# A change to a kernel

A Trainium2 kernel in raw Bass. Each change is traced through the code before it is run; then its result is given, and at the end why.

## The inputs

From the reference program:

~~~python
D_MODEL = 1024
BATCH = 1
SEQ = 512
DEPTH = 1
GRID_W = 64
CTX_LEN = 256
H_RET = 4
RET_DK = 128
RET_DV = 128
RET_W = H_RET * RET_DV
H_GDN = 4
GDN_DK = 128
GDN_DV = 128
GDN_W = H_GDN * GDN_DV
SHORT_CONV = 3
CHUNK = 128
ROPE_BASE = 10000.0
N_STATE = 2 * RET_W + 2 * GDN_W + 4 * H_GDN
N_QUERY = 2 * RET_W + 2 * GDN_W + 2 * D_MODEL
N_IN = N_STATE + N_QUERY
N_EXPERTS = 64
TOP_K = 8
N_GROUPS = 8
TOPK_GROUPS = 4
D_EXPERT = 256
D_SHARED = 256
ROUTED_SCALE = 2.5
EXPERT_BLOCK = 128
EPS = 1e-6
D_MIX = D_MODEL
CONV_CH = D_MIX // 2
CONV_WIDTH = 31
N_HEADS = 8
HEAD_DIM = (D_MIX - CONV_CH) // N_HEADS
ATTN_W = N_HEADS * HEAD_DIM
NA_ROWS = 8
NA_COLS = 16
QB_W = 16
KB_W = 32
N_EXPERTS_2 = 16
D_EXPERT_2 = 2048
EC_FACTOR = 2
N_MOD = 6
NEG_INF = -1e30
W_IN_COLS = 2 * CONV_CH + 3 * ATTN_W
_drawn_inputs = setup_inputs
def setup_inputs(seed=0):
    out = dict(first_inputs(seed))
    for name, value in second_inputs(seed + 1).items():
        if name != "x":
            out[name + "_2"] = value
    return out
def setup_inputs(seed=0):
    import zlib
    import numpy as np
    out = dict(_drawn_inputs(seed))
    spreads = {}
    factors = {'norm_mix_post': 3.65,
     'norm_ffn_post': 5.486,
     'ret_gn_w': 4.362,
     'gdn_norm_w': 4.1,
     'ctx_2': 3.268,
     'b_mod_2': 4.5,
     'norm_mix_g_2': 8.0,
     'conv_b_2': 8.0,
     'conv_ln_g_2': 8.0,
     'conv_ln_b_2': 8.0,
     'rpb_2': 8.0,
     'norm_ffn_g_2': 8.0}
    for name, (base, spread) in spreads.items():
        noise = np.random.default_rng([zlib.crc32(name.encode()), seed]).standard_normal(out[name].shape)
        drawn = base * np.exp(spread * noise) if base else spread * noise
        out[name] = jnp.asarray(drawn.astype(out[name].dtype))
    for name, factor in factors.items():
        out[name] = (out[name] * factor).astype(out[name].dtype)
    return out
~~~

## The kernel

This version passes the check below. Parts that the changes do not touch are left out, as marked.

~~~python
from contextlib import ExitStack
import concourse.bass as bass
import numpy as np
from concourse import mybir
ALU = mybir.AluOpType
ACT = mybir.ActivationFunctionType
F32 = mybir.dt.float32
I32 = mybir.dt.int32
U32 = mybir.dt.uint32
AX = mybir.AxisListType.X
EPS = 1e-6
NX, NC = 4, 2
# ... lines 13 to 54 left out
    cols, at = {}, 0
# ... lines 56 to 61 left out
class Signal:
    def __init__(self, sem, unit):
        self.sem, self.unit, self.n, self.table, self.total = sem, unit, 0, {}, None
    def up(self, *step):
        self.n += self.unit
        assert self.total is None or self.n <= self.table[step], (step, self.n)
        if self.total is None:
            self.table[step] = self.n
        return self.sem, self.unit
    def at(self, *step):
        return self.sem, self.table[step] if self.total is not None else 0
# ... lines 73 to 76 left out
class Signals:
    def __init__(self, nc, ctx):
        self.nc, self.ctx, self.by = nc, ctx, {}
# ... lines 80 to 83 left out
    def dma(self, name):
        return self(name, 16)
# ... lines 86 to 91 left out
class Area:
    def __init__(self, arena, lo, hi):
        self.arena, self.at, self.hi = arena, lo, hi
    def __call__(self, n):
        a = self.at
        self.at += n
        assert self.at <= self.hi, (self.at, self.hi)
        return self.arena[:, a:a + n]
# ... lines 100 to 105 left out
def hs(h):
    return slice(h * 128, (h + 1) * 128)
class Kernel:
    W = 53100
    def __init__(self, nc, ctx, I, out):
        self.nc, self.I, self.out = nc, I, out
        self.S = Signals(nc, ctx)
        self.arena = ctx.enter_context(nc.sbuf_tensor("arena", [128, self.W], F32))
        self.ps = [ctx.enter_context(nc.psum_tensor(f"b{i}", [128, 512], F32)) for i in range(8)]
        cst = Area(self.arena, 0, self.W)
# ... lines 116 to 127 left out
        self.HT = ar(8 * 768).rearrange("p (k n) -> p k n", k=8)
        self.keep1 = ar.at
# ... lines 130 to 138 left out
    def area(self, lo, hi=None):
        return Area(self.arena, lo, hi or self.W)
    def tiny(self, n):
        self.small_at += n
        assert self.small_at <= 1024
        return self.small[:, self.small_at - n:self.small_at]
class Norm:
    def __init__(self, K, name, tiles, bufs, trash, ssc, dstT, banks, shared=True):
        self.shared = shared
        self.K, self.name, self.tiles, self.bufs, self.trash = K, name, tiles, bufs, trash
        self.ssc, self.dstT, self.banks = ssc, dstT, banks
        S = K.S
        self.mm, self.dve, self.act, self.pool = S("norm_mm"), S("norm_dve"), S("norm_act"), S("norm_pool")
# ... lines 152 to 184 left out
    def last(self, half):
        return ("out",) if self.shared or half else ("first",)
# ... lines 187 to 225 left out
        self.K, self.name, self.rows, self.gains, self.banks = K, name, rows, gains, banks
        S = K.S
        self.mm, self.dve, self.act = S("rows_mm"), S("rows_dve"), S("rows_act")
# ... lines 229 to 261 left out
def first_rows(K):
    S, C, I, ps, msb = K.S, K.C, K.I, K.ps, K.msb
    ar = K.area(K.keep1)
# ... lines 265 to 269 left out
    piece = lambda k: ring[k // 3][:, (k % 3) * 2048:(k % 3 + 1) * 2048]
    came_w = [S.dma(f"modw{k}") for k in range(8)]
    came_c, came_c2, came_b, came_const = S.dma("cvec"), S.dma("cvec2"), S.dma("modb"), S.dma("consts")
    came_gain, came_x, came_cx = S.dma("gains"), S.dma("x"), S.dma("cx")
    mm, dve, act_ = S("first_mm"), S("first_dve"), S("first_act")
    rows = Rows(K, "first", [(S1c, 0, "selc", None, 0.0), (A1c, 1, "selc", 0, 1.0),
                             (S1x, 0, "selx", None, 0.0), (A1x, 1, "selx", 0, 1.0)], gains, range(3, 8))
    hb = [ring[0][:, i * 1024:(i + 1) * 1024] for i in range(3)]
    norm = Norm(K, "mix1", [(K.X[:, i, :], A1x, S1x, i * 128) if i < 4 else (cx[:, i - 4, :], A1c, S1c, i * 128)
                            for i in range(6)], hb, ring[1][:, 0:1024], ss, K.HT, range(8), shared=False)
    K.norm1, K.first_mm = norm, mm
    def sp(e):
        e.dma_start(K.scT[0], I["cT"]).then_inc(*came_c.up())
        e.dma_start(K.scT[1], I["cT_2"]).then_inc(*came_c2.up())
        e.dma_start(msb[:, 0, :], I["bmod"][:, 0, :]).then_inc(*came_b.up("first"))
        for k in range(0, 8, 2):
            e.dma_start(piece(k), I["w_mod"][0, k]).then_inc(*came_w[k].up())
        e.dma_start(K.CT, I["consts"]).then_inc(*came_const.up())
        e.dma_start(cx, I["ctx"].rearrange("(t p) d -> p t d", p=128)).then_inc(*came_cx.up("first"))
    def act(e):
        for k in range(1, 8, 2):
            e.dma_start(piece(k), I["w_mod"][0, k]).then_inc(*came_w[k].up())
        e.dma_start(gains, I["gains"][:, 0:1, :]).then_inc(*came_gain.up("first"))
        e.dma_start(K.X, I["x"].rearrange("(t p) d -> p t d", p=128)).then_inc(*came_x.up("first"))
# ... lines 294 to 299 left out
        def ready(e, i):
            if i == 0:
                e.wait_ge(*came_x.at("first"))
                e.wait_ge(*mm.at("rows"))
                e.wait_ge(*dve.at("eps"))
            if i == 4:
                e.wait_ge(*came_cx.at("first"))
        norm.run_act(e, ready)
    def dve_(e):
        e.memset(K.eps, EPS).then_inc(*dve.up("eps"))
        e.wait_ge(*came_b.at("first"))
# ... lines 311 to 314 left out
        e.wait_ge(*came_gain.at("first"))
        for n in range(4):
            rows.take_dve(e, n)
        e.wait_ge(*came_cx.at("first"))
# ... lines 319 to 322 left out
    def pe(e):
        e.wait_ge(*act_.at("silu", 0))
        for k in range(8):
            e.wait_ge(*came_w[k].at())
            quarters = piece(k).rearrange("p (f g y) -> p g f y", f=2, g=4)
            for g in range(4):
                x = e.matmul(ps[0][32 * g:32 * g + 2, :].rearrange("p (f y) -> p f y", f=2), K.scT[0][:, k, :],
                             quarters[:, g], start=(k == 0), stop=(k == 7), skip_group_check=True)
        x.then_inc(*mm.up("rows"))
        e.wait_ge(*came_const.at())
        e.wait_ge(*dve.at("row", 3))
        for n in range(4):
            rows.spread(e, n)
        rows.done(e)
        norm.transposes(e)
    return pe, dve_, act, pool, sp
def projections(K):
    S, C, I, ps, HT = K.S, K.C, K.I, K.ps, K.HT
    ar = K.area(K.keep1)
    K.FM = FM = ar(12 * 772).rearrange("p (b n) -> p b n", b=12)
    K.RK = RK = ar(3072).rearrange("p (t n) -> p t n", t=6)
    K.RV = RV = ar(3072).rearrange("p (t n) -> p t n", t=6)
    K.RQ = RQ = ar(2048).rearrange("p (t n) -> p t n", t=4)
    GABf = ar(96)
    K.GAB = GABf.rearrange("p (t n) -> p t n", t=6)
    K.keep2 = ar.at
    ar(128)
    cw = ar(36).rearrange("p (b n) -> p b n", b=12)
    wr = [ar(4096).rearrange("p (k n) -> p k n", k=8) for _ in range(2)]
# ... lines 352 to 355 left out
    K.lg, K.alog, K.dtb = lgs[:, 0:8], lgs[:, 8:16], lgs[:, 16:24]
    came_w = [S.dma("win0"), S.dma("win1")]
    came_ab, came_cw, came_lg = S.dma("wab"), S.dma("convw"), S.dma("decays")
    mm, dve, act_, pool_ = S("proj_mm"), S("proj_dve"), S("proj_act"), S("proj_pool")
    K.proj_act, K.proj_dve, K.proj_pool, K.came_lg = act_, dve, pool_, came_lg
# ... lines 361 to 373 left out
    by = lambda i: act_ if groups[i][4] == "A" else dve
    parts = [i for i, g in enumerate(groups) if g[0] == "abT"]
    chunk = {1: 2, 2: 3, 3: 5, 4: 0, 5: 1, 6: 4}
    def sp(e):
        e.wait_ge(*K.first_mm.at("rows"))
        e.dma_start(wab, I["w_ab"]).then_inc(*came_ab.up())
        e.dma_start(cw, I["convw"]).then_inc(*came_cw.up())
        e.dma_start(lgs, I["small"]).then_inc(*came_lg.up())
        for ci in range(1, 7):
            if ci > 2:
                e.wait_ge(*mm.at(of(ci - 2)[-1]))
            e.dma_start(wr[ci % 2], I["w_in"][chunk[ci]].rearrange("p (k n) -> p k n", k=8)).then_inc(*came_w[ci % 2].up(ci))
    def pe(e):
        K.norm1.done(e)
        for i, (kind, ci, dst, where, _) in enumerate(groups):
            if i == of(ci)[0]:
                e.wait_ge(*(came_w[ci % 2].at(ci) if ci else came_ab.at()))
            if i >= 8:
                e.wait_ge(*by(i - 8).at("out", i - 8))
            p, w = ps[i % 8], wr[ci % 2]
            if kind == "ab":
                for j in parts:
                    e.wait_ge(*by(j).at("out", j))
                for t in range(6):
                    x = e.matmul(p[:, t * 16:(t + 1) * 16], abT[:, hs(t)], C["pick"], start=True, stop=True)
                x.then_inc(*mm.up(i))
                continue
            for k in range(8):
                if kind == "abT":
                    _, lo, n = where
                    r = slice(32 * (k % 4), 32 * (k % 4) + 32)
                    x = e.matmul(p[r, 0:n], wab[:, k, :], HT[:, k, lo:lo + n], start=(k < 4), stop=(k >= 4), skip_group_check=True)
                elif kind in "gvq":
                    f, lo, n = where
                    x = e.matmul(p[:, 0:n], w[:, k, hs(f)], HT[:, k, lo:lo + n], start=(k == 0), stop=(k == 7))
                else:
                    x = e.matmul(p[:, :], HT[:, k, hs(where)], w[:, k, :], start=(k == 0), stop=(k == 7))
            x.then_inc(*mm.up(i))
# ... lines 412 to 461 left out
    K.wrq, K.came_wrq = wr[0], came_w[0]
    K.rope_k = Rope(K, "k", RK)
    K.rope_q = Rope(K, "q", RQ)
    return pe, dve_, act, pool, sp
class Rope:
    def __init__(self, K, name, M):
        C, S = K.C, K.S
# ... lines 469 to 471 left out
        self.u = [K.arena[:, K.X0 + k * 1024:K.X0 + (k + 1) * 1024].rearrange("p (t h d) -> p t h d", t=4, h=4) for k in range(3)]
        h4 = M[:, 0:4, :].rearrange("p t (h z d) -> p t h z d", h=4, z=2)
        self.t1, self.t2 = h4[:, :, :, 0, :], h4[:, :, :, 1, :]
    def dve(self, e):
# ... lines 476 to 480 left out
        e.tensor_tensor(self.t1, u[2], u[1], ALU.subtract).then_inc(*v.up(n, "first"))
# ... lines 482 to 487 left out
class ModRows:
    def __init__(self, K, mring, mres):
        S, I = K.S, K.I
        self.K, self.mring = K, mring
        blocks = [(I["w_mod"], I["bmod"], 0, b, K.msb[:, b, :]) for b in (1, 2)]
# ... lines 493 to 530 stand in the diff
            j = n // 16
            d = self.blocks[j][4]
            e.wait_ge(*self.mm.at(n))
            e.wait_ge(*self.came_b.at(j))
            for g in range(4):
                r = slice(32 * g, 32 * g + 2)
                e.tensor_tensor(d[r, :], self.K.ps[7][r, :], d[r, :], ALU.add).then_inc(*self.dve.up(j, g))
def by_heads(K):
    S, FM, ps = K.S, K.FM, K.ps
    ar = K.area(K.keep2)
    ar(128), ar(36)
    K.KT = KT = ar(3072).rearrange("p (h n) -> p h n", h=4)
    K.QT = QT = ar(2048).rearrange("p (h n) -> p h n", h=4)
    K.KM = KM = ar(3072).rearrange("p (t n) -> p t n", t=6)
    K.VM = VM = ar(3072).rearrange("p (t n) -> p t n", t=6)
    K.keep3 = ar.at
    GQ = K.arena[:, K.R0:K.R0 + 2048].rearrange("p (t n) -> p t n", t=4)
# ... lines 548 to 550 left out
    mm, dve, act_, pool_ = S("heads_mm"), S("heads_dve"), S("heads_act"), S("heads_pool")
    K.heads_mm, K.heads_dve, K.heads_act, K.heads_pool = mm, dve, act_, pool_
# ... lines 553 to 560 left out
    by = lambda i: act_ if on_act(i) else dve
    def pe(e):
        for s in (K.proj_dve, K.proj_act, K.proj_pool):
            e.wait_ge(*s.end())
        for i, (kind, t) in enumerate(groups):
            if i >= 7:
                e.wait_ge(*by(i - 7).at("out", i - 7))
            if (kind, t) == ("kt", 0):
                e.wait_ge(*dve.at("l2", "k"))
            if (kind, t) == ("qt", 0):
                e.wait_ge(*dve.at("l2", "q"))
            p = ps[i % 7]
            if kind == "rq":
                if t == 0:
                    e.wait_ge(*K.came_wrq.at(6))
                for k in range(8):
                    x = e.matmul(p[:, :], K.HT[:, k, hs(t)], K.wrq[:, k, :], start=(k == 0), stop=(k == 7))
                x.then_inc(*mm.up(i))
                continue
            for h in range(4):
                if kind in "vkq":
                    src = FM[:, "kvq".index(kind) * 4 + h, col(t):col(t) + 128]
                else:
                    src = (KM if kind == "kt" else GQ)[:, t, hs(h)]
                x = e.transpose(p[:, hs(h)], src, K.ident)
            x.then_inc(*mm.up(i))
# ... lines 587 to 643 left out
    def sp(e):
        pass
    return pe, dve_, act, pool, sp
# ... lines 647 to 649 left out
def retention(K):
    S, C, ps = K.S, K.C, K.ps
    RK, RV, RQ, FM, GAB = K.RK, K.RV, K.RQ, K.FM, K.GAB
    lg, alog, dtb = K.lg, K.alog, K.dtb
    fa = K.area(K.keep1, K.keep1 + 3088)
# ... lines 655 to 662 left out
    K.keep4 = ar.at
    ra = K.area(K.R0, K.R0 + 4096)
    K.RO = RO = ra(2048).rearrange("p (t n) -> p t n", t=4)
    K.GO = ra(2048).rearrange("p (t n) -> p t n", t=4)
# ... lines 667 to 669 left out
    K.LA = LA = K.tiny(48).rearrange("p (t n) -> p t n", t=6)
    K.BE = BE = K.tiny(48).rearrange("p (t n) -> p t n", t=6)
# ... lines 672 to 674 left out
    mm, dve, act_, pool_ = S("ret_mm"), S("ret_dve"), S("ret_act"), S("ret_pool")
    K.ret = (mm, dve, act_, pool_)
# ... lines 677 to 750 left out
    def dve_(e):
# ... lines 752 to 755 left out
        e.tensor_tensor(DT, DT, per_col(C["up"], 4), ALU.mult).then_inc(*dve.up("dt", 0))
# ... lines 757 to 785 left out
        e.tensor_scalar(w2, w1, 2.0, None, ALU.add).then_inc(*dve.up("sp", 0))
        e.wait_ge(*dve.now())
        e.reciprocal(w2, w2).then_inc(*dve.up("sp", 1))
        e.wait_ge(*dve.now())
        e.tensor_tensor(w1, w1, w2, ALU.mult).then_inc(*dve.up("sp", 2))
        e.wait_ge(*dve.now())
        e.tensor_tensor(w2, w1, w1, ALU.mult).then_inc(*dve.up("sp", 3))
        e.wait_ge(*dve.now())
        e.tensor_scalar(w3, w2, 1.0 / 19, 1.0 / 17, ALU.mult, ALU.add).then_inc(*dve.up("sp", 4))
# ... lines 795 to 800 left out
        e.scalar_tensor_tensor(out=w3, in0=w3, scalar=2.0, in1=w1, op0=ALU.mult, op1=ALU.mult).then_inc(*dve.up("sp", 5))
        e.wait_ge(*dve.now())
        e.scalar_tensor_tensor(out=LA, in0=LA, scalar=0.0, in1=w3, op0=ALU.max, op1=ALU.add).then_inc(*dve.up("sp", 6))
# ... lines 804 to 822 left out
    def sp(e):
        pass
    return pe, dve_, act, pool, sp
def delta_rule(K):
    S, C, ps = K.S, K.C, K.ps
    KT, QT, KM, VM, LA, BE, GO = K.KT, K.QT, K.KM, K.VM, K.LA, K.BE, K.GO
    gw = K.area(K.keep1, K.keep2)
    gl = K.area(K.X0, K.X0 + 4096)
    S_ = [gl(512), gl(512)]
    sets = [{n: gw(512) for n in ("A", "AA", "XX", "bv", "kt", "ET", "EG")} for _ in range(3)]
    for x in sets:
        x["BT"], x["off"] = gw(256), gw(256)
# ... lines 835 to 842 stand in the diff
    units = []
    for s in range(6):
        for d in range(2):
# ... lines 846 to 851 stand in the diff
            first.setdefault(t, n)
    half = lambda b: slice(64 * b, 64 * b + 64)
    h64 = lambda ap: ap.rearrange("p (h n) -> p h n", h=4)
    by4 = lambda ap: ap.rearrange("p (o m) -> p o m", o=1).broadcast_to([ap.shape[0], 4, ap.shape[1]])
    def under_way(tick):
        return [(n, tick - LAG * n) for n in range(12) if 0 <= tick - LAG * n < PHASES]
# ... lines 858 to 876 left out
    order = [(n, u) for tick in range(ticks) for uses in (small_uses, large_uses) for n, ph in under_way(tick) for u in uses(n, ph)]
    bank = {x: ps[i % 7] for i, x in enumerate(order)}
    before = {x: order[i - 7] for i, x in enumerate(order) if i >= 7}
    def evacuated(e, x):
# ... lines 881 to 884 left out
        elif u == "T" or u[0] == "P" or u == ("XX", 6) or (u == "O" and first[units[n][2]] == n):
# ... lines 886 to 898 left out
    def pe(e):
        all_of(e, *K.ret)
        for tick in range(ticks):
            for n, ph in under_way(tick):
                for u in small_uses(n, ph):
                    pe_small(e, n, u)
# ... lines 905 to 912 stand in the diff
        X, XT, P, BT = B["XX"][:, 0:256], B["XX"][:, 256:512], B["A"][:, 0:256], B["BT"]
        kind, lv = u
        p = free(e, n, u)
        near, far = half(d), half(1 - d)
        if kind == "P" and lv < 6:
            e.wait_ge(*pool_.at(n, "BT", lv))
            e.wait_ge(*dve.at(n, ("XX", lv - 1)))
            for h in range(4):
                for b in range(2):
                    x = e.matmul(p[half(b), half(h)], BT[half(b), half(h)], X[half(b), half(h)], start=True, stop=True, skip_group_check=True)
        elif kind == "P":
            e.wait_ge(*dve.at(n, ("XX", 5)))
            for h in range(4):
                x = e.matmul(p[far, half(h)], B["off"][near, half(h)], X[near, half(h)], start=True, stop=True, skip_group_check=True)
        elif lv < 6:
            e.wait_ge(*act_.at(n, ("P", lv)))
            for h in range(4):
                for b in range(2):
                    if lv < 5 or b == d:
                        e.matmul(p[half(b), half(h)], XT[half(b), half(h)], P[half(b), half(h)], start=True, stop=True, skip_group_check=True)
            for h in range(4):
                for b in range(2):
                    x = e.matmul(p[half(b), 256 + 64 * h:320 + 64 * h], P[half(b), half(h)], XT[half(b), half(h)], start=True, stop=True, skip_group_check=True)
        else:
            e.wait_ge(*act_.at(n, ("P", 6)))
            for h in range(4):
                at = h * 128 + 64 * (1 - d)
                x = e.matmul(p[near, half(h)], P[far, half(h)], XTF[d][far, at:at + 64], start=True, stop=True, skip_group_check=True)
# ... lines 941 to 992 left out
    def act(e):
        all_of(e, *K.ret)
        for tick in range(ticks):
            for n, ph in under_way(tick):
                for kind, lv in small_uses(n, ph):
                    act_small(e, n, kind, lv)
            for n, ph in under_way(tick):
# ... lines 1000 to 1012 left out
    def act_large(e, n, ph):
# ... lines 1014 to 1035 left out
        elif ph == 17 and t < 4 and first[t] == n:
            e.wait_ge(*mm.at(n, "O"))
            e.activation(GO[:, t, :], bank[n, "O"][:, :], ACT.Copy).then_inc(*act_.up(n, "O"))
    def dve_(e):
        all_of(e, *K.ret)
        for d in range(2):
            e.memset(XTF[d], 0.0).then_inc(*dve.up("clear", d))
        for tick in range(ticks):
            for n, ph in under_way(tick):
# ... lines 1045 to 1052 stand in the diff
        XX = B["XX"]
        if ph == 3:
            a = CCOLS["lev0" if d == 0 else "levT0"][0]
            pair = K.CT[:, a:a + 128].rearrange("p (u o n) -> p u o n", u=2, o=1).broadcast_to([128, 2, 4, 64])
            e.wait_ge(*act_.at(n, "blocksT", 1))
# ... lines 1058 to 1078 left out
    def dve_large(e, n, ph):
        s, d, t = units[n]
        B = sets[n % 3]
        be = BE[:, t, d * 4:d * 4 + 4]
# ... lines 1083 to 1116 left out
        elif ph == 17:
            if t < 4 and first[t] != n:
                e.wait_ge(*mm.at(n, "O"))
                e.wait_ge(*act_.at(first[t], "O"))
# ... lines 1121 to 1125 left out
                    e.tensor_copy(S_[d], p[:, :]).then_inc(*dve.up(n, "S"))
# ... lines 1127 to 1130 left out
                    e.tensor_tensor(S_[d], S_[d], p[:, :], ALU.add).then_inc(*dve.up(n, "S"))
    def pool(e):
        all_of(e, *K.ret)
        for tick in range(ticks):
            for n, ph in under_way(tick):
                pool_small(e, n, ph)
            for n, ph in under_way(tick):
# ... lines 1138 to 1142 left out
        be = BE[:, t, d * 4:d * 4 + 4]
# ... lines 1144 to 1163 left out
            e.tensor_tensor(heads(B["A"]), heads(B["A"]), per_col(C[stri], 4), ALU.mult).then_inc(*pool_.up(n, "A"))
        elif ph == 1 and t < 4:
            e.wait_ge(*act_.at(n, "ET"))
            e.tensor_tensor(heads(B["ET"]), heads(B["ET"]), per_col(C[inclT], 4), ALU.mult).then_inc(*pool_.up(n, "ET"))
# ... lines 1168 to 1175 stand in the diff
    RO, GO = K.RO, K.GO
    ar = K.area(K.keep1)
    RYT = heads(ar(2048))
    GYT = heads(ar(2048))
# ... lines 1180 to 1182 left out
    gw2 = ar(1024)
    wr = [ar(4096) for _ in range(3)]
# ... lines 1185 to 1188 left out
    K.KFc = KFc = RYf[:, 0:1024].rearrange("p (b n) -> p b n", b=4)
    K.VTc = VTc = RYf[:, 1024:2048].rearrange("p (t n) -> p t n", t=2)
    K.A1x, K.S1x = GYf[:, 0:1024], GYf[:, 1024:2048]
    cbufs = [GT[:, i, 1024:2048] for i in range(2)]
    K.ss2 = ss2 = K.tiny(20)
    K.H2T = K.area(K.base1)(4096).rearrange("p (k n) -> p k n", k=8)
    r1, r2, r3 = K.tiny(16), K.tiny(16), K.tiny(16)
    K.ssm = ssm = K.tiny(12)
    RO3 = RO.rearrange("p t (h d) -> p (t h) d", h=4)
    GO3 = GO.rearrange("p t (h d) -> p (t h) d", h=4)
    q1 = K.arena[:, K.X0:K.X0 + 2048].rearrange("p (a d) -> p a d", a=16)
    q2 = K.arena[:, K.X0 + 2048:K.X0 + 4096].rearrange("p (a d) -> p a d", a=16)
    MT = K.area(K.keep1)(4096).rearrange("p (k n) -> p k n", k=8)
    HTc = K.area(K.base1 + 4096)(2048).rearrange("p (k n) -> p k n", k=8)
    came_gnw, came_x, came_gain, came_rows = S.dma("gnw"), S.dma("xagain"), S.dma("gainsout"), S.dma("rows2")
    came_w = [S.dma(f"wout{i}") for i in range(3)]
    mm, dve, act_, pool_ = S("out_mm"), S("out_dve"), S("out_act"), S("out_pool")
    K.mix = (mm, dve, act_, pool_)
    K.came_rows = came_rows
    chunks = [I["w_in"][c] for c in range(6, 12)] + [I["w_ro"], I["w_go"], I["w_o"][0], I["w_o"][1]]
    gains = GT[:, :, 1024:2048]
    rows = Rows(K, "out", [(K.G1, 2, "selx", 1, 0.0), (K.S2, 3, "selx", None, 0.0), (K.A2, 4, "selx", 2, 1.0),
                           (K.G2, 5, "selx", 3, 0.0)], gains, range(3, 8))
    rows2 = Rows(K, "block2", [(S1c, 0, "selc", None, 0.0), (A1c, 1, "selc", 0, 1.0), (K.S1x, 0, "selx", None, 0.0),
                               (K.A1x, 1, "selx", 0, 1.0)], gw2.rearrange("p (n d) -> p n d", n=1), range(4, 8))
# ... lines 1214 to 1218 left out
    K.norm2, K.rows_first2 = norm, rows2
    came_cx, came_gain2, K.came_h2 = S.dma("cx2"), S.dma("gains2"), S.dma("h2rows")
    kept = K.came_h2
    groups = [("gate", n, t) for n in range(6) for t in range(4)]
# ... lines 1223 to 1226 left out
    def evacuated(e, g):
        if g[0] == "gate":
            e.wait_ge(*act_.at(*g))
        elif g[0] in ("ryt", "gyt"):
            e.wait_ge(*(act_ if g[1] % 2 == 0 else dve).at(*g))
        elif g[0] in ("ro", "go"):
            e.wait_ge(*dve.at(*g))
        else:
            e.wait_ge(*(dve if g[2] else act_).at(*g))
# ... lines 1236 to 1248 stand in the diff
                e.dma_start(cx, I["ctx_2"].rearrange("(t p) d -> p t d", p=128)).then_inc(*came_cx.up("block2"))
        e.dma_start(wr[1], I["w_in_2"][3]).then_inc(*came_w[1].up("k"))
        e.wait_ge(*mm.at("mt", 3, 1))
        e.dma_start(gains, I["gains"]).then_inc(*came_gain.up("out"))
        e.wait_ge(*pool_.at("gy", 1))
        e.wait_ge(*dve.at("ry", 1))
        e.dma_start(gw2, I["gains_2"][:, 0, :]).then_inc(*came_gain2.up("first"))
        rows.done(e)
        all_of(e, K.modrows.out)
        e.dma_start(K.msb, K.modd).then_inc(*came_rows.up())
        for t in range(4):
            if t == 3:
                e.wait_ge(*mm.at("wo", 3, 0))
                e.dma_start(wr[2], I["w_in_2"][4]).then_inc(*came_w[2].up("v"))
            e.wait_ge(*norm.pool.at("ffn1", "row", t))
            e.dma_start(K.h2d[t * 128:(t + 1) * 128, :], norm.bufs[t]).then_inc(*kept.up(t))
    def pe(e):
        all_of(e, *K.gdn[1:])
        all_of(e, K.modrows.dve)
        for i, g in enumerate(groups):
            if i >= 8:
                evacuated(e, groups[i - 8])
            p = bank[g]
# ... lines 1272 to 1281 stand in the diff
                else:
                    e.wait_ge(*pool_.at("gy"))
                for h in range(4):
                    x = e.transpose(p[:, hs(h)], (RO if g[0] == "ryt" else GO)[:, g[1], hs(h)], K.ident)
            elif g[0] in ("ro", "go"):
                kind, t, c = g
                if (t, c) == (0, 0):
                    n = 6 if kind == "ro" else 7
                    e.wait_ge(*came_w[n % 3].at(n))
                    e.wait_ge(*act_.at("gyt", 2))
                    e.wait_ge(*dve.at("gyt", 3))
                w = heads(wr[0 if kind == "ro" else 1])
# ... lines 1294 to 1335 left out
    def wo(e, t):
        for c in range(2):
            e.wait_ge(*came_w[(8 + c) % 3].at(8 + c))
            w = wr[(8 + c) % 3].rearrange("p (k n) -> p k n", k=8)
# ... lines 1340 to 1342 left out
    def context(e, kind, i):
        p = ps[(4, 5, 0, 1)[i] if kind == "k" else 2 + i]
        if i == 0:
            e.wait_ge(*came_w[1 if kind == "k" else 2].at(kind))
# ... lines 1347 to 1354 left out
        w = wr[1 if kind == "k" else 2].rearrange("p (k n) -> p k n", k=8)
# ... lines 1356 to 1361 left out
    def act(e):
        all_of(e, *K.gdn)
        for n in range(6):
            for t in range(4):
                e.wait_ge(*mm.at("gate", n, t))
                dst = (RG, GZ)[n][:, t, :] if n < 2 else GT[:, t, (n - 2) * 512:(n - 1) * 512]
                e.activation(dst, bank["gate", n, t][:, :], ACT.Silu if n < 2 else ACT.Sigmoid).then_inc(*act_.up("gate", n, t))
# ... lines 1369 to 1405 left out
        for f in range(4):
            take(e, "k", f)
        rows2.take_act(e, 2)
        norm.out_act(e, 2)
        for t in range(2):
            take(e, "v", t)
# ... lines 1412 to 1416 left out
    def take(e, kind, i):
        e.wait_ge(*mm.at(kind, i))
        if kind == "k":
            e.activation(KFc[:, i, :], ps[(4, 5, 0, 1)[i]][:, 0:256], ACT.Copy).then_inc(*act_.up(kind, i))
        else:
            e.activation(VTc[:, i, :], ps[2 + i][:, :], ACT.Copy).then_inc(*act_.up(kind, i))
    def dve_(e):
# ... lines 1424 to 1440 left out
        e.wait_ge(*came_gnw.at())
        e.wait_ge(*dve.now())
        e.tensor_tensor(RO, RO, per_col(gw2[:, 0:512], 4), ALU.mult).then_inc(*dve.up("ry", 1))
        e.wait_ge(*dve.now())
        e.wait_ge(*act_.at("gate", 0, 3))
# ... lines 1446 to 1450 left out
        e.wait_ge(*act_.at("gate", 5, 3))
# ... lines 1452 to 1469 left out
        for t in range(4):
# ... lines 1471 to 1477 left out
            if t == 0:
                e.wait_ge(*came_gain2.at("first"))
# ... lines 1480 to 1494 left out
    def pool(e):
# ... lines 1496 to 1500 left out
        e.wait_ge(*came_gnw.at())
        e.tensor_tensor(GO, GO, per_col(gw2[:, 512:1024], 4), ALU.mult).then_inc(*pool_.up("gy", 1))
        e.wait_ge(*pool_.now())
        e.wait_ge(*act_.at("gate", 1, 3))
# ... lines 1505 to 1508 left out
    return pe, dve_, act, pool, sp
# ... lines 1510 to 1515 left out
def experts(K):
    S, C, I, ps = K.S, K.C, K.I, K.ps
    H2T = K.H2T
    hi = K.area(K.base1 + 4096, K.keep1)
    XG = [hi(512) for _ in range(4)]
    ar = K.area(K.keep1)
# ... lines 1522 to 1526 left out
    K.after_ring = ar.at
# ... lines 1528 to 1532 left out
    rows = K.area(K.R0, K.R0 + 3072)
# ... lines 1534 to 1556 left out
    came_wr, came_rb = S.dma("wrt"), S.dma("rbias")
    came_gu, came_dn = [S.dma(f"gu{i}") for i in range(3)], [S.dma(f"dn{i}") for i in range(3)]
    came_xg, yout = [S.dma(f"xg{i}") for i in range(6)], [S.dma(f"yout{i}") for i in range(4)]
    mm, dve, act_, pool_ = S("moe_mm"), S("moe_dve"), S("moe_act"), S("moe_pool")
    began, zeroed = [S.dma("sums0"), S.dma("sums1")], S.dma("zeros")
# ... lines 1562 to 1582 left out
    def load(e, w):
        n, r = number[w], place_of(w)
        if w:
            ex = 0 if isinstance(e, Count) else e.value_load(ERK.bitcast(I32)[0:1, ranks[w - 1]:ranks[w - 1] + 1], min_val=0, max_val=63)
        if n >= 3:
            freed(e, n, "gu")
        e.dma_start(GUB[r], I["w_gu"][bass.ds(ex, 1)][0] if w else I["w_gus"]).then_inc(*came_gu[r].up(w))
        if n >= 3:
            freed(e, n, "dn")
        e.dma_start(DNB[r], I["w_dn"][bass.ds(ex, 1)][0] if w else I["w_dns"]).then_inc(*came_dn[r].up(w))
    def sp(e):
        e.wait_ge(*K.mix[0].at("k", 3))
        K.rows_first2.done(e)
        e.dma_start(wrt, I["w_rt"]).then_inc(*came_wr.up())
        e.dma_start(rbias, I["rbias"]).then_inc(*came_rb.up())
        load(e, 0)
        K.norm2.done(e)
        all_of(e, K.came_h2, *K.mix)
        e.wait_ge(*dve.at("clear"))
        for i, y in enumerate(rest):
            e.dma_start(y, XGf[:, 0:512].rearrange("p (o d) -> p o d", o=1).broadcast_to([128, 8, 512])).then_inc(*zeroed.up(i))
        e.wait_ge(*dve.at("erk"))
        load(e, 1)
        e.wait_ge(*dve.at("exi"))
        e.dma_start(K.ovd[0:1, :], NOV.bitcast(I32)[0:1, :]).then_inc(*came_ov.up(0))
        e.dma_start(K.ovd[1:1 + MORE, :].rearrange("e o -> o (e)"), EXI.bitcast(I32)[0:1, :]).then_inc(*came_ov.up(1))
        load(e, 2)
        e.wait_ge(*act_.at("ws"))
        e.dma_start(K.slotd[:, 1:65], GI.bitcast(I32)[:, BLOCKS:BLOCKS + 64]).then_inc(*came_ov.up(2))
        e.dma_start(K.slotd[:, 65:129], WS.bitcast(I32)[:, BLOCKS:BLOCKS + 64]).then_inc(*came_ov.up(3))
        for n, w in enumerate(order):
            if w is None:
                ov_sp(e, n)
            elif w > 2:
                if n >= 3 and order[n - 3] is None:
                    ov_end(e)
                load(e, w)
    def pe(e):
# ... lines 1621 to 1663 left out
        for u in range(2):
            for j in range(2):
                x = e.matmul(ps[7][64 * j:64 * j + 64, u * 160:u * 160 + 160], K.ident[:, 64 * u:64 * u + 64], TB, start=True, stop=True, skip_group_check=True)
        x.then_inc(*mm.up("table2"))
        tokens_T(e, 0)
        for i in range(N + 1):
            if i == MID:
                ov_pe(e)
            if i < N:
# ... lines 1673 to 1677 left out
                for k in range(8):
                    for j in range(2):
                        x = e.matmul(ps[i % 2][64 * j:64 * j + 64, 0:256], XGT[i % 2][:, k % 4, (k // 4) * 64:(k // 4) * 64 + 64],
                                     GUB[place_of(w)][:, k, j * 256:(j + 1) * 256], start=(k == 0), stop=(k == 7), skip_group_check=True)
# ... lines 1682 to 1684 left out
            if i > 0:
# ... lines 1686 to 1691 left out
                for j in range(2):
                    for c in range(2):
                        x = e.matmul(ps[4 + q % 2][64 * c:64 * c + 64, :], HDT[q % 2][:, 64 * j:64 * j + 64],
                                     DNB[place_of(w)][:, j, c * 512:(c + 1) * 512], start=(j == 0), stop=(j == 1), skip_group_check=True)
# ... lines 1696 to 1781 left out
        up = XGT[n % 2].rearrange("p c n -> p (c n)")[:, 0:256].rearrange("p (j f) -> p j f", j=2)
# ... lines 1783 to 1978 left out
    came_ov = S.dma("ovn")
# ... lines 1980 to 1989 left out
    def ov_sp(e, k):
# ... lines 1991 to 1994 left out
        counts["sp"] = n = more(e)
# ... lines 1996 to 2001 left out
    def ov_end(e):
        if isinstance(e, Count):
            return
        e.wait_ge(o["free"], counts["sp"] * 16 + 16)
# ... lines 2006 to 2031 left out
    def ov_pe(e):
        if isinstance(e, Count):
            return
        with e.Fori(0, more(e)) as i:
# ... lines 2036 to 2041 left out
            for k in range(8):
                for j in range(2):
                    x = e.matmul(b_gu[64 * j:64 * j + 64, 0:256], xtr[:, k % 4, (k // 4) * 64:(k // 4) * 64 + 64],
                                 GUB[place_of(None)][:, k, j * 256:(j + 1) * 256], start=(k == 0), stop=(k == 7), skip_group_check=True)
# ... lines 2046 to 2072 left out
    K.moe = (mm, dve, act_, pool_, *yout)
    return pe, dve_, act, pool, sp
def combine(K):
    S, ps, X = K.S, K.ps, K.X
    at = K.area(K.keep1 + 8192)
# ... lines 2078 to 2086 left out
    K.norm3, K.comb = norm_x, dve
    def sp(e):
        all_of(e, *K.moe)
        for t in range(4):
            for i, Y in enumerate((YA, YB, YC)):
                e.dma_start(Y[t], tile[i][t]).then_inc(*came_y[3 * t + i].up("y", t))
    def begin(e):
        e.wait_ge(*came_y[0].at("y", 0))
    def pe(e):
        begin(e)
# ... lines 2097 to 2146 left out
def projections2(K):
    S, I, ps, HT = K.S, K.I, K.ps, K.HT
    ar = K.area(K.keep1 + 2048)
    fm = lambda n: ar(4 * n).rearrange("p (b n) -> p b n", b=4)
    K.QF, K.KF = QF, KF = fm(512), fm(512)
    K.VT = VT = ar(2048).rearrange("p (t n) -> p t n", t=4)
    K.VC, K.CY, K.YCT, K.YAT = VC, CY, YCT, YAT = fm(542), fm(512), fm(512), fm(512)
    K.RPB = [ar(896).rearrange("p (m n) -> p m n", m=14) for _ in range(2)]
    cw = fm(32)
    K.lnr = lnr = ar(1024)
    gain = ar(1024)
    K.keep5 = ar.at
    wr = [ar(4096), ar(4096), K.area(K.keep1 + 12504)(4096)]
    came_cw, K.came_ln, came_gain = S.dma("convw2"), S.dma("lnr"), S.dma("gains2")
    came_w = [S.dma("win2_0"), S.dma("win2_1"), S.dma("win2_2")]
    mm, dve, act_, pool_ = S("proj2_mm"), S("proj2_dve"), S("proj2_act"), S("proj2_pool")
    K.proj2 = (mm, dve, act_, pool_)
    norm = K.norm3
    K.rows_b2 = rows = Rows(K, "block2b", [(K.G1, 2, "selx", None, 0.0), (K.S2, 3, "selx", None, 0.0), (K.G2, 5, "selx", None, 0.0),
                                           (K.A2, 4, "selx", 0, 1.0)], gain.rearrange("p (n d) -> p n d", n=1), range(4, 8))
# ... lines 2167 to 2172 left out
    by = lambda i: dve if groups[i][0] == "vc" else act_
    def sp(e):
        for ci in range(5):
            if ci == 2:
                norm.done(e)
                e.wait_ge(*K.comb.at("x", 3))
            if ci >= 3:
                e.wait_ge(*mm.at(number["sg" if ci == 3 else "v", 3]))
            e.dma_start(wr[place[ci]], I["w_in_2"][chunk[ci]]).then_inc(*came_w[place[ci]].up(ci))
            if ci == 2:
                e.dma_start(cw, I["convw_2"]).then_inc(*came_cw.up())
                e.dma_start(lnr, I["lnr_2"]).then_inc(*K.came_ln.up())
                e.dma_start(gain, I["gains_2"][:, 1, :]).then_inc(*came_gain.up("second"))
    def pe(e):
        for i, (kind, ci, where) in enumerate(groups):
            if kind == "v" and where < 2:
                norm.transpose(e, where)
            if i == 2:
                norm.transpose(e, 2)
                norm.transpose(e, 3)
                norm.done(e)
            if (kind, where) in (("v", 2), ("v", 3)):
                e.wait_ge(*act_.at("out", 6))
                e.wait_ge(*dve.at("out", 7))
                for n in range(2 * where - 4, 2 * where - 2):
                    rows.spread(e, n)
            e.wait_ge(*came_w[place[ci]].at(ci))
            if kind == "v":
                norm.out(e, where)
            if i >= 8:
                e.wait_ge(*by(i - 8).at("out", i - 8))
            if 12 <= i < 16:
                rows.done(e)
            p, w = ps[i % 8], wr[place[ci]].rearrange("p (k n) -> p k n", k=8)
            for k in range(8):
                if kind == "v":
                    x = e.matmul(p[:, :], HT[:, k, hs(where)], w[:, k, :], start=(k == 0), stop=(k == 7))
                else:
                    x = e.matmul(p[:, :], w[:, k, hs(where)], HT[:, k, 0:512], start=(k == 0), stop=(k == 7))
            x.then_inc(*mm.up(i))
# ... lines 2213 to 2258 left out
def attention(K):
    S, C, I, ps = K.S, K.C, K.I, K.ps
# ... lines 2261 to 2270 left out
    K.wo = wo = [wo_area(4096).rearrange("p (k n) -> p k n", k=8) for _ in range(2)]
    K.YM = YM = K.VC.rearrange("p b n -> p (b n)")[:, 0:2048].rearrange("p (t n) -> p t n", t=4)
    CY4 = CY.rearrange("p b n -> p (b n)").rearrange("p (t n) -> p t n", t=4)
    came_r = [S.dma(f"rpb{i}") for i in range(4)]
    K.came_wo = came_wo = [S.dma("wo2_0"), S.dma("wo2_1")]
    mm, dve, act_, pool_ = S("att_mm"), S("att_dve"), S("att_act"), S("att_pool")
    K.att = (mm, dve, act_, pool_)
    PARTS = (((0, 0, 4),), ((0, 4, 2), (1, 0, 2)), ((1, 2, 4),))
    on_dve = lambda part, n: part == 0 or (part == 2 and n % 2 == 1)
    def sp(e):
        all_of(e, *K.proj2)
        for c in range(5):
            if c == 4:
                e.wait_ge(*mm.at("values", 2, 5))
                for i in range(2):
                    e.dma_start(wo[i], I["w_out_2"][i]).then_inc(*came_wo[i].up())
                continue
            if c >= 2:
                e.wait_ge(*dve.at("bias", 4 * (c - 2) + 3, 1))
            for h in (2 * c, 2 * c + 1):
                e.dma_start(RPB[h % 4], I["rpb_2"][h]).then_inc(*came_r[h % 4].up(h))
# ... lines 2292 to 2317 left out
    def pe(e):
        all_of(e, *K.proj2)
        for n in range(20):
            if n < 16:
                scores(e, n)
            if 1 <= n <= 16:
                spread(e, n - 1)
            if n >= 5 and n % 4 != 0:
                values(e, (n - 5) // 4, ((0, 1), (2, 3), (4, 5))[n % 4 - 1])
            if n == 0:
                for t in range(4):
                    if t >= 2:
                        e.wait_ge(*act_.at("ym", t - 2))
                    for b in range(4):
                        x = e.transpose(ps[6 + t % 2][:, hs(b)], CY[:, b, hs(t)], K.ident)
                    x.then_inc(*mm.up("ym", t))
# ... lines 2334 to 2457 left out
    S, ps, X = K.S, K.ps, K.X
# ... lines 2459 to 2462 left out
    K.H2Tf, K.H2a, K.wrt2 = under(4096), under(2048), under(128)
    K.after2 = under.at
    K.H2b = K.arena[:, K.keep1 + 8192:K.keep1 + 10240]
    K.H2 = [K.H2a[:, 0:1024], K.H2a[:, 1024:2048], K.H2b[:, 0:1024], K.H2b[:, 1024:2048]]
    H2T, wrt = K.H2Tf.rearrange("p (k n) -> p k n", k=8), K.wrt2.rearrange("p (k n) -> p k n", k=8)
    K.came_wr2 = S.dma("wrt2")
# ... lines 2469 to 2547 left out
def experts2(K):
# ... lines 2549 to 2568 left out
    NR = len(slots)
# ... lines 2570 to 2573 left out
    came = [S.dma(f"ring{i}") for i in range(NR)]
# ... lines 2575 to 2578 left out
    pieces = []
# ... lines 2580 to 2590 left out
    def sp(e):
        all_of(e, *K.att)
        e.dma_start(K.wrt2, I["w_rt_2"].rearrange("p k n -> p (k n)")).then_inc(*K.came_wr2.up())
        for i, (kind, n, q, *part) in enumerate(pieces):
            if i == 3:
                opened(e)
                e.dma_start(tokens, I["tokens_2"]).then_inc(*came_gf.up("tokens"))
                e.dma_start(gfin, I["gfin_2"]).then_inc(*came_gf.up("gfin"))
            if i == 4:
                for t in range(4):
                    e.wait_ge(*norm.pool.at("ffn2", "row", t))
                    e.dma_start(K.h2d[t * 128:(t + 1) * 128, :], K.H2[t]).then_inc(*kept.up(t))
                all_of(e, kept)
                norm.done(e)
            if i == 5:
                e.wait_ge(*pool_.at("g2h", 1))
            if i == 6:
                e.wait_ge(*mm.at("route", 3))
            if i >= NR:
                e.wait_ge(*mm.at("piece", pieces[i - NR]))
            cs = slice(part[0] * 2048, part[0] * 2048 + 2048) if part else slice(0, 4096)
            e.dma_start(slots[i % NR][:, cs], source[kind][n, q][:, cs]).then_inc(*came[i % NR].up("w", i))
        for t in range(4):
            e.wait_ge(*dve.at("final", t))
            e.dma_start(K.out[0, t * 128:(t + 1) * 128, :], X[:, t, :]).then_inc(*sent.up(t))
        for s in S.by.values():
            if s.total:
                e.wait_ge(*s.end())
    def weights(e, u):
        i = at[u]
        e.wait_ge(*came[i % NR].at("w", i))
# ... lines 2622 to 2665 left out
    def gate_up(e, n):
# ... lines 2667 to 2669 left out
        for two in range(4):
            for kind, b in (("g", 0), ("u", 2)):
# ... lines 2672 to 2674 left out
                for kb in (2 * two, 2 * two + 1):
                    for u in range(4):
                        c, hf, at_w = u // 2, u % 2, (kb % 2) * 2048 + u * 512
                        x = e.matmul(ps[b + c][64 * hf:64 * hf + 64, :], XS[q % 2][:, kb, (n % 2) * 64:(n % 2) * 64 + 64],
                                     w[:, at_w:at_w + 512], start=(kb == 0), stop=(kb == 7), skip_group_check=True)
                x.then_inc(*mm.up("piece", (kind, n, two)))
    def down(e, n):
# ... lines 2682 to 2685 left out
        for u in [u for u in pieces if u[:2] == ("d", n)]:
# ... lines 2687 to 2694 left out
            x.then_inc(*mm.up("piece", u))
    def back(e, n):
        e.wait_ge(*dve.at("st", n))
        e.wait_ge(*dve.at("y", n))
        for t in range(4):
            for hf in range(2):
                if t:
                    e.wait_ge(*dve.at("add", n, t - 1, hf))
                elif n:
                    e.wait_ge(*dve.at("add", n - 1, 3, hf))
                    if n % 2 == 1:
                        e.wait_ge(*(dve if hf else act_).at("tokens", n // 2))
                else:
                    e.wait_ge(*(dve if hf else act_).at("tokens", 0))
                r = slice(64 * hf, 64 * hf + 64)
                e.matmul(ps[6 + hf][:, :], ST[n % 2][r, hs(t)], Y2[n % 2][r, :], start=True, stop=True).then_inc(*mm.up("back", n, t, hf))
    def act(e):
# ... lines 2712 to 2715 left out
        for n in range(17):
            if n < 16:
                if n:
                    e.wait_ge(*dve.at("hid", n - 1, 1))
                e.wait_ge(*mm.at("piece", ("g", n, 3)))
# ... lines 2721 to 2730 left out
    def tokens_act(e, q):
        if q >= 2:
            e.wait_ge(*mm.at("piece", ("u", 2 * q - 3, 3)))
        e.wait_ge(*mm.at("tokens", q, 0))
        e.activation(XS[q % 2][:, 0:4, :], heads(ps[6][:, :]), ACT.Copy).then_inc(*act_.up("tokens", q))
    def tokens_dve(e, q):
        if q >= 2:
            e.wait_ge(*mm.at("piece", ("u", 2 * q - 3, 3)))
        e.wait_ge(*mm.at("tokens", q, 1))
        e.tensor_copy(XS[q % 2][:, 4:8, :], heads(ps[7][:, :])).then_inc(*dve.up("tokens", q))
    def dve_(e):
# ... lines 2742 to 2770 left out
        for n in range(17):
            if n < 16:
                e.wait_ge(*mm.at("piece", ("u", n, 3)))
# ... lines 2774 to 2778 left out
            if n > 0:
                q = n - 1
                e.wait_ge(*mm.at("piece", [u for u in pieces if u[:2] == ("d", q)][-1]))
# ... lines 2782 to 2791 left out
            if n > 0:
                q = n - 1
                for t in range(4):
                    for hf in range(2):
                        o = X[:, t, hf * 512:(hf + 1) * 512]
                        e.wait_ge(*mm.at("back", q, t, hf))
                        if q:
                            e.wait_ge(*dve.at("add", q - 1, t, hf))
                        e.tensor_tensor(o, o, ps[6 + hf][:, :], ALU.add).then_inc(*dve.up("add", q, t, hf))
# ... lines 2801 to 2857 left out
def layouts(i):
# ... lines 2859 to 2921 left out
    pieces = lambda m, n: m.reshape(16, 4, n, 128, -1).transpose(0, 1, 3, 2, 4).reshape(16, 4, 128, 4096)
# ... lines 2923 to 2935 left out
~~~

## The check

Each version is built for the chip and then run in the instruction-level simulator with its race detector on. The run must end, and the outputs must be finite and agree with the reference within bounds. A version can fail by a data race, a semaphore race, a deadlock, NaN or inf, wrong values, a read of memory that it has not written, or a refusal by the build. The simulator fills memory that was never written with NaN and refuses most reads of bytes that still belong to an earlier tile.

## Change 1, to the kernel above

~~~diff
--- before.py
+++ after.py
@@ -493,38 +493,38 @@
         blocks += [(I["w_mod_2"], I["bmod_2"], 1, b, mres) for b in range(3)]
         self.blocks = blocks
         self.pieces = [(j, hf, k) for j in range(5) for hf in range(2) for k in range(8)]
-        self.came = [S.dma("modp0"), S.dma("modp1")]
+        self.came = [S.dma(n) for n in ("modp0", "modp1", "wout1", "wout2")]
         self.came_b, self.out = S.dma("modbias"), S.dma("modout")
         self.mm, self.dve = S("modrow_mm"), S("modrow_dve")
     def load(self, e, n):
         if n < len(self.pieces):
             j, hf, k = self.pieces[n]
             w, _, _, b, _ = self.blocks[j]
-            if n >= 2:
-                e.wait_ge(*self.mm.at(n - 2))
-            e.dma_start(self.mring[n % 2], w[b, k, :, hf * 1024:(hf + 1) * 1024]).then_inc(*self.came[n % 2].up(n))
+            if n >= 4:
+                e.wait_ge(*self.mm.at(n - 4))
+            e.dma_start(self.mring[n % 4], w[b, k, :, hf * 1024:(hf + 1) * 1024]).then_inc(*self.came[n % 4].up("mod", n))
     def sp(self, e, n):
         j = n // 16
         _, bm, _, b, dst = self.blocks[j]
         if n == 0:
-            self.load(e, 0)
-            self.load(e, 1)
+            for first in range(4):
+                self.load(e, first)
         if n % 16 == 0:
             if j > 2:
                 e.wait_ge(*self.out.at(j - 1))
             e.dma_start(dst, bm[:, b, :]).then_inc(*self.came_b.up(j))
-        self.load(e, n + 2)
+        self.load(e, n + 4)
         if n % 16 == 15 and j >= 2:
             e.wait_ge(*self.dve.at(j, 3))
             e.dma_start(self.K.modd[:, b, :], dst).then_inc(*self.out.up(j))
     def pe(self, e, n):
         j, hf, k = self.pieces[n]
-        e.wait_ge(*self.came[n % 2].at(n))
+        e.wait_ge(*self.came[n % 4].at("mod", n))
         if n % 16 == 0 and n:
             e.wait_ge(*self.dve.at(j - 1, 3))
         for g in range(4):
             x = e.matmul(self.K.ps[7][32 * g:32 * g + 2, hf * 256:(hf + 1) * 256], self.K.scT[self.blocks[j][2]][:, k, :],
-                         self.mring[n % 2][:, g * 256:(g + 1) * 256], start=(k == 0), stop=(k == 7), skip_group_check=True)
+                         self.mring[n % 4][:, g * 256:(g + 1) * 256], start=(k == 0), stop=(k == 7), skip_group_check=True)
         x.then_inc(*self.mm.up(n))
     def take(self, e, n):
         if n % 16 == 15:
@@ -835,8 +835,12 @@
         x["vn"], x["qe"] = gl(512), gl(512)
         x["g"], x["eg"], x["neg"] = K.tiny(4), K.tiny(4), K.tiny(8)
     XTF = [gw(512), gw(512)]
-    mring = [K.arena[:, K.keep4:K.keep4 + 1024], K.arena[:, K.keep4 + 1024:K.keep4 + 2048]]
-    rows = ModRows(K, mring, gw(512))
+    mres = gw(512)
+    mring = [K.arena[:, K.keep4:K.keep4 + 1024], K.arena[:, K.keep4 + 1024:K.keep4 + 2048], gw(1024), gw(1024)]
+    K.gate0 = K.arena[:, K.keep1 + 13824:K.keep1 + 17408], K.arena[:, K.keep4 + 2048:K.keep4 + 2560]
+    K.came_gate0 = S.dma("wout0")
+    assert K.keep1 + 17408 <= K.keep2
+    rows = ModRows(K, mring, mres)
     mm, dve, act_, pool_ = S("gdn_mm"), S("gdn_dve"), S("gdn_act"), S("gdn_pool")
     K.gdn = (mm, dve, act_, pool_)
     K.modrows = rows
@@ -846,6 +850,7 @@
             units.append((s, d, ((4, 5, 0, 1, 2, 3) if d == 0 else (5, 4, 3, 2, 1, 0))[s]))
     LAG, PHASES = 6, 18
     ticks = LAG * 11 + PHASES
+    pieces_of = lambda tick: range(2 * tick, 2 * tick + 2) if tick < 18 else range(tick + 18, min(tick + 19, 80))
     first = {}
     for n, (s, d, t) in enumerate(units):
         if t < 4:
@@ -905,8 +910,8 @@
             for n, ph in under_way(tick):
                 for u in large_uses(n, ph):
                     pe_large(e, n, u)
-            if tick < len(rows.pieces):
-                rows.pe(e, tick)
+            for piece in pieces_of(tick):
+                rows.pe(e, piece)
     def pe_small(e, n, u):
         s, d, t = units[n]
         B = sets[n % 3]
@@ -1045,8 +1050,8 @@
                 dve_small(e, n, ph)
             for n, ph in under_way(tick):
                 dve_large(e, n, ph)
-            if tick < len(rows.pieces):
-                rows.take(e, tick)
+            for piece in pieces_of(tick):
+                rows.take(e, piece)
     def dve_small(e, n, ph):
         s, d, t = units[n]
         B = sets[n % 3]
@@ -1168,8 +1173,11 @@
     def sp(e):
         all_of(e, *K.ret)
         for tick in range(ticks):
-            if tick < len(rows.pieces):
-                rows.sp(e, tick)
+            for piece in pieces_of(tick):
+                rows.sp(e, piece)
+        e.wait_ge(*rows.mm.at(79))
+        e.dma_start(K.gate0[0], K.I["w_in"][6][:, 0:3584]).then_inc(*K.came_gate0.up("gate", 0))
+        e.dma_start(K.gate0[1], K.I["w_in"][6][:, 3584:4096]).then_inc(*K.came_gate0.up("gate", 1))
     return pe, dve_, act, pool, sp
 def mixer_out(K):
     S, C, I, ps, HT, X = K.S, K.C, K.I, K.ps, K.HT, K.X
@@ -1236,13 +1244,17 @@
     def sp(e):
         all_of(e, *K.gdn)
         all_of(e, K.modrows.mm, K.modrows.dve)
-        e.dma_start(gw2, I["gnw"]).then_inc(*came_gnw.up())
-        for n in range(10):
+        for n in range(1, 10):
             if n == 9:
                 e.wait_ge(*mm.at("go", 3, 1))
-            elif n >= 3:
+            elif n >= 4:
                 e.wait_ge(*mm.at("gate", n - 3, 3))
+            elif n == 3:
+                e.wait_ge(*mm.at("gate", 0, 0))
             e.dma_start(wr[n % 3], chunks[n]).then_inc(*came_w[n % 3].up(n))
+            if n == 3:
+                e.wait_ge(*mm.at("gate", 0, 3))
+                e.dma_start(gw2, I["gnw"]).then_inc(*came_gnw.up())
             if n == 4:
                 e.wait_ge(*dve.at("sums"))
                 e.dma_start(X, I["x"].rearrange("(t p) d -> p t d", p=128)).then_inc(*came_x.up("again"))
@@ -1272,10 +1284,11 @@
             if g[0] == "gate":
                 _, n, t = g
                 if t == 0:
-                    e.wait_ge(*came_w[n % 3].at(n))
-                w = wr[n % 3].rearrange("p (k n) -> p k n", k=8)
+                    e.wait_ge(*(came_w[n % 3].at(n) if n else K.came_gate0.at("gate", 1)))
                 for k in range(8):
-                    x = e.matmul(p[:, :], HT[:, k, hs(t)], w[:, k, :], start=(k == 0), stop=(k == 7))
+                    w = wr[n % 3] if n else K.gate0[k // 7]
+                    at = k * 512 if n else k % 7 * 512
+                    x = e.matmul(p[:, :], HT[:, k, hs(t)], w[:, at:at + 512], start=(k == 0), stop=(k == 7))
             elif g[0] in ("ryt", "gyt"):
                 if g[0] == "ryt":
                     e.wait_ge(*dve.at("ry"))
~~~

### Trace

1. Hunks in order.
   - ModRows: the ring goes from 2 to 4 slots. Its semaphores become `modp0`, `modp1`, `wout1`, `wout2`, with keys `("mod", n)`, and the look-ahead becomes 4.
   - delta_rule set-up: `mres` is named, two `gw(1024)` slots are added, and `K.gate0` is two arena slices with semaphore `wout0`.
   - `pieces_of`: two pieces a tick for 18 ticks, then one.
   - pe, dve and sp loops follow `pieces_of`. sp ends with two DMAs into `gate0`.
   - mixer_out sp: load 0 is dropped, load 3 waits for gate (0,0), and the `gw2` load moves behind gate (0,3).
   - mixer_out pe: gate 0 reads `gate0`; other gates read flat 512-column slices of `wr`.

2. Does `pieces_of` cover 0..79 once? Tick 0 gives 0,1; tick 17 gives 34,35; tick 18 gives 36; tick 61 gives 79. Tick 62 gives `range(80, 80)` and tick 63 gives `range(81, 80)`, both empty. `ticks` = 6*11+18 = 84, so all 80 run. pe, dve and sp share the function.

3. Space, in columns from `keep1`. Three sets take 7*512+256+256 = 4096 each, 12288 in all. `XTF` ends at 13312 and `mres` at 13824, its old place. The new slots are 13824..14848 and 14848..15872. `keep2` is 9264+3072+3072+2048+96 = 17552, so `gw` fits and `17408 <= 17552` holds.

4. What do the new slots overwrite? RV (12336..15408) and part of RQ (15408..17456). sp opens with `all_of(e, *K.ret)`, covering every compute engine of retention. GAB starts at 17456, above `gate0[0]`'s end at 17408. None of the delta rule's bindings names RV or RQ. Closed.

5. Ring by hand. `sp(0)` loads 0..3, then the bias, then piece 4 after `mm.at(0)`. `sp(40)` loads 44 into slot 0 after mm 40. `sp(75)` loads 79 after mm 75; from 76 on nothing loads. PE's `mm.at(n - 4)` follows its wait on `came[n % 4].at("mod", n - 4)`, so each slot has at most one DMA in flight on its semaphore. The Trainium skill's DMA page warns that two in-flight DMAs sharing a semaphore can satisfy a wait early; one per slot avoids that.

6. Can the tick packing lock up? PE at piece 16 waits for `dve.at(0, 3)`. Piece 15 is the second piece of tick 7 and piece 16 the first of tick 8. DVE takes 15 at the end of its tick 7, after PE has issued its tick 7 work. The other boundaries are 32 (tick 16), 48 (tick 30) and 64 (tick 46), each in a later tick than its predecessor. `sp(47)` waits for `dve.at(2, 3)`, which needs piece 47, loaded back at `sp(43)`. Piece 52 needs `sp(48)`, whose bias waits for `out.at(2)`, already issued. No cycle.

7. The bias semaphore: can bias 1 meet the wait for bias 0? `sp(15)` still waits for mm 15 through `load(19)`, as `load(17)` did, before `sp(16)` issues bias 1. The relative position of bias issues and mm waits is exactly preserved, so the change brings no earlier bias DMA.

8. Shared names. Pieces n%4=2 count `wout1` and n%4=3 count `wout2`, 20 pieces or 320 each. mixer_out continues them: `came_w[1].up(1)` reaches 336. All ups are on sp in program order, matching the table. Keys `("mod", n)`, `(n,)`, `("k",)` and `("v",)` are distinct. `all_of(e, K.modrows.mm, K.modrows.dve)` precedes load 1, so pieces 78 and 79 have landed and been consumed.

9. `wout0`: two DMAs are in flight together. Could a wait see a mixture? The only wait on the pair is `K.came_gate0.at("gate", 1)` = 32, the total of both, and nothing waits for 16. The next increment is load 3, behind `mm.at("gate", 0, 0)`, which PE raises after passing 32. Closed.

10. Writing `gate0`. `gate0[0]` is 13824..17408, over ring slots 2 and 3. sp issues it after `rows.mm.at(79)`; all piece reads are then complete and all piece writes were awaited by PE. `mres`, possibly still being sent to `modd`, ends at 13824 and is untouched. `gate0[1]` is `keep4+2048..keep4+2560`, directly past slot 1. `keep4` and total arena use are in left-out lines, so the bound against 53100 cannot be formed.

11. Gate 0 indexing: k=0..6 reads `gate0[0]` at 0..3072 plus 512, and k=7 has `k // 7` = 1 and `k % 7` = 0, reading `gate0[1][:, 0:512]`. The DMAs split chunk 6 at 3584 = 7*512. For other n, `k*512` over flat 4096 equals the old k-view. Both matmul operands remain in SBUF and each output stays 512 fp32 columns, one PSUM bank by the skill's PSUM page.

12. Does mixer_out overwrite `gate0` too early? RYT and GYT end at 4096. Lines 1180-1182 are left out; RG, GZ and GT need 2048+2048+8192 columns by their indexing. If they stand there, `gw2` is 16384..17408 and `wr[0]` begins at 17408, exactly past `gate0[0]`. The moved `gw2` load agrees with that overlap. On this layout load 3 into `wr[0]`, issued after only gate (0,0), is disjoint from the weights still being read.

13. Other writers. The `gw2` DMA waits for `mm.at("gate", 0, 3)`. If RG is the buffer overlapping `gate0`, its t=3 block starts at 13824 at the earliest and is written after gate (0,3). GZ and GT writes follow later gates, and PE's matmuls complete in program order. `wr[2]` ends at 29696; `keep3` is 17552+11428 = 28980, and slots at `keep4` live beside KT..VM, so `keep4+2048` lies at 31028 or higher if the retention area follows `keep3`. The `cx` load sits in the n=4 block, after gate (1,3). Closed on that layout.

14. Does delaying `gw2` stall anyone in a circle? DVE and Pool wait on `came_gnw`; PE's gates wait only for loads and for ACT's evacuations. sp's n=4 wait for `dve.at("sums")` is the new neighbour: `sums` would have to precede the gnw wait or follow it, and either way gnw is already issued at n=3 on completed gate work. Loads 1 and 2 need no wait: their old contents were released by `K.gdn`.

15. Weighing. Every traced wait has its producer, and no order is left to queue issue alone among the changed accesses. The riskiest new access is load 3 into `wr[0]` beside gate 0's remaining reads, closed by the layout of step 12. The next is the `gw2` overwrite, closed by `e.wait_ge(*mm.at("gate", 0, 3))`. What remains is the unseen extent of `keep4` and of lines 1180-1182. The forecast is a pass.

Verdict before the run: it passes the check (chance of passing: 83 in 100).

### Result

The version passed the check. It also gave the right result on a Trainium2 chip.

## Why change 1 passed

A near version failed with a semaphore race:

~~~text
SemaphoreRace: SP (I-18069) increments semaphore 144:wout0 from 32 to 48 and is not ordered after PE (I-3657)'s wait for it >= 32, which can be met by SP (I-18059) (incremented it to 16), SP (I-18060) (incremented it to 32) and also by SP (I-18060) (incremented it to 32) and this update: on hardware the wait may pass after either.
~~~

From that version to this one:

~~~diff
--- before.py
+++ after.py
@@ -1250,4 +1250,6 @@
             elif n >= 4:
                 e.wait_ge(*mm.at("gate", n - 3, 3))
+            elif n == 3:
+                e.wait_ge(*mm.at("gate", 0, 0))
             e.dma_start(wr[n % 3], chunks[n]).then_inc(*came_w[n % 3].up(n))
             if n == 3:
~~~

The easiest place to break is semaphore `wout0`, which now carries three loads close together. At the end of delta_rule, `K.came_gate0.up("gate", 0)` and `K.came_gate0.up("gate", 1)` bring it to 16 and 32. Load 3 in mixer_out, `came_w[n % 3].up(n)` with n = 3, brings it to 48.

PE's wait for gate 0 is `K.came_gate0.at("gate", 1)`, at least 32. It means that both pieces have landed only if the third load cannot count before they have.

The line that ensures this is `e.wait_ge(*mm.at("gate", 0, 0))` before load 3. PE raises that signal on a matmul issued after its wait for 32 has passed.

The near version differs only by lacking that wait. Its message names SP's increment "from 32 to 48" as "not ordered after PE (I-3657)'s wait for it >= 32". That increment is load 3, the third that the printed code makes on `wout0`, and 32 is the value that gate 0's wait asks for.

The deciding rule comes from the message: an increment that could also meet a wait must be ordered after it, or after the increments that the wait counts. The Trainium skill's DMA page gives the hardware reason: in-flight DMAs sharing a semaphore can fill the count before one has fully landed. The near version on a chip is not run.

The trace in hindsight. The forecast was right. Step 9 decided it, tracing 16, 32 and the gated third increment. Step 15's "closed by the layout of step 12" holds for the memory access it speaks of, but it leaves out the semaphore: the layout answers only memory overlap, and the near version with the same layout failed on `wout0`; the line of step 9 closes it.

Steps 12 and 13 rested on left-out lines. Step 13 tested RG's t=3 block only: had the order been GT, GZ, RG, RG would start at 14336 and its t=0 block would lie in `gate0[0]`. The pass speaks against such an overlap. It also speaks against an overrun of the arena by `gate0[1]`, step 10's doubt. The message shows that `wout0` is one shared semaphore.

To carry over. When a prefetch moves to an earlier phase but keeps a semaphore that later loads reuse, check that the next increment is issued only after a signal raised past the consumer's wait, or after the increments which that wait counts; disjoint destination buffers do not supply that order.
